# A change to a kernel

A Trainium2 kernel in Tile. Each change is traced through the code before it is run; then its result is given, and at the end why.

## The inputs

From the reference program:

~~~python
D_MODEL = 2048
BATCH = 1
SEQ = 256
DEPTH = 1
GRID_W = 64
HEAD_DIM = 128
N_HEADS = D_MODEL // HEAD_DIM
N_HEADS_NA = N_HEADS // 4
N_HEADS_DIL = N_HEADS - N_HEADS_NA
W_NA = N_HEADS_NA * HEAD_DIM
W_DIL = N_HEADS_DIL * HEAD_DIM
NA_ROWS = 8
NA_COLS = 16
NA_QCOLS = 16
NA_KCOLS = NA_QCOLS + NA_COLS
DIL_PAIRS = ((128, 1), (512, 4), (2048, 16))
D_FF = 5632
PLE_DIM = 256
ROPE_THETA = 10000.0
EPS = 1e-6
NEG = -1e30
kernel_name = "hymba_style_na_dilated_macaron_encoder"
_drawn_inputs = setup_inputs
def setup_inputs(seed: int = 0) -> dict:
    key = jax.random.key(seed)
    ks = jax.random.split(key, 24)
    D = D_MODEL
    f32 = jnp.float32
    def nrm(k, shape, scale):
        return jax.random.normal(k, shape, f32) * scale
    def gain(k):
        return 1.0 + 0.05 * jax.random.normal(k, (DEPTH, D), f32)
    return {
        "x": nrm(ks[0], (BATCH, SEQ, D), 1.0),
        "p": nrm(ks[1], (DEPTH, BATCH, SEQ, PLE_DIM), 1.0),
        "ffn1_pre_g": gain(ks[2]),
        "ffn1_w_gate": nrm(ks[3], (DEPTH, D, D_FF), D ** -0.5),
        "ffn1_w_up": nrm(ks[4], (DEPTH, D, D_FF), D ** -0.5),
        "ffn1_w_down": nrm(ks[5], (DEPTH, D_FF, D), D_FF ** -0.5),
        "ffn1_post_g": gain(ks[6]),
        "mix_pre_g": gain(ks[7]),
        "w_qkv": nrm(ks[8], (DEPTH, D, 3 * D), D ** -0.5),
        "na_rpb": nrm(ks[9], (DEPTH, N_HEADS_NA, 2 * NA_ROWS - 1, 2 * NA_COLS - 1), 0.1),
        "out_g": gain(ks[10]),
        "w_o": nrm(ks[11], (DEPTH, D, D), D ** -0.5),
        "mix_post_g": gain(ks[12]),
        "ffn2_pre_g": gain(ks[13]),
        "ffn2_w_gate": nrm(ks[14], (DEPTH, D, D_FF), D ** -0.5),
        "ffn2_w_up": nrm(ks[15], (DEPTH, D, D_FF), D ** -0.5),
        "ffn2_w_down": nrm(ks[16], (DEPTH, D_FF, D), D_FF ** -0.5),
        "ffn2_post_g": gain(ks[17]),
        "ple_pre_g": gain(ks[18]),
        "w_ple_gate": nrm(ks[19], (DEPTH, D, D), D ** -0.5),
        "w_ple_proj": nrm(ks[20], (DEPTH, PLE_DIM, D), PLE_DIM ** -0.5),
        "ple_post_g": gain(ks[21]),
    }
def setup_inputs(seed=0):
    import zlib
    import numpy as np
    out = dict(_drawn_inputs(seed))
    spreads = {}
    factors = {'ffn2_pre_g': 2.84, 'ffn2_post_g': 4.12, 'ple_pre_g': 18.896, 'ple_post_g': 3.03}
    for name, (base, spread) in spreads.items():
        noise = np.random.default_rng([zlib.crc32(name.encode()), seed]).standard_normal(out[name].shape)
        drawn = base * np.exp(spread * noise) if base else spread * noise
        out[name] = __import__('jax').numpy.asarray(drawn.astype(out[name].dtype))
    for name, factor in factors.items():
        out[name] = (out[name] * factor).astype(out[name].dtype)
    return out
~~~

## The kernel

This version passes the check below.

~~~python
from contextlib import ExitStack
import concourse.bass as bass
import concourse.tile as tile
from concourse import mybir
from concourse.masks import make_identity
from concourse._compat import with_exitstack
F32 = mybir.dt.float32
F32R = mybir.dt.float32r
AF = mybir.ActivationFunctionType
ALU = mybir.AluOpType
AX = mybir.AxisListType
PSUM = bass.MemoryType.PSUM
P = 128
D = 2048
S = 256
NT = S // P
DFF = 5632
PLE = 256
HD = 128
GW = 64
NB = 512
KB = NB // P
EPS = 1e-6
FF_GROUPS = (4, 4, 3)
SUPER = 8
MID = 3
BIG = 3.0e38
@with_exitstack
def encoder_layer(ctx: ExitStack, tc: tile.TileContext, a: dict, out: bass.AP):
    nc = tc.nc
    const = ctx.enter_context(tc.tile_pool(name="const", bufs=1))
    resid = ctx.enter_context(tc.tile_pool(name="resid", bufs=1))
    acts = ctx.enter_context(tc.tile_pool(name="acts", bufs=1))
    wpool = ctx.enter_context(tc.tile_pool(name="wpool", bufs=3))
    gpool = ctx.enter_context(tc.tile_pool(name="gpool", bufs=3))
    work = ctx.enter_context(tc.tile_pool(name="work", bufs=2))
    small = ctx.enter_context(tc.tile_pool(name="small", bufs=4))
    ps_acc = ctx.enter_context(tc.tile_pool(name="ps_acc", bufs=4, space=PSUM))
    ps_tr = ctx.enter_context(tc.tile_pool(name="ps_tr", bufs=2, space=PSUM))
    ps_o = ctx.enter_context(tc.tile_pool(name="ps_o", bufs=2, space=PSUM))
    ident = const.tile([P, P], F32, name="ident")
    make_identity(nc, ident)
    mhalf = const.tile([P, 8], F32, name="mhalf")
    nc.gpsimd.memset(mhalf, -0.5)
    def load_pairs(w, r0, nk, c0, g, piece=4):
        pairs = []
        for k0 in range(0, nk, piece):
            n = min(piece, nk - k0)
            raw = wpool.tile([P, 4, NB], F32, name="raw", bufs=3)
            rows_ = w[r0 + k0 * P : r0 + (k0 + n) * P, c0 : c0 + NB]
            raw_loads.append(nc.sync.dma_start(raw[:, :n], rows_.rearrange("(k p) n -> p k n", p=P)))
            for j in range(0, n, 2):
                wh = wpool.tile([P, 2, NB], F32R, name="wh", bufs=7)
                wl = wpool.tile([P, 2, NB], F32R, name="wl", bufs=7)
                if g is None:
                    nc.scalar.copy(wh, raw[:, j : j + 2])
                    nc.vector.tensor_tensor(wl, raw[:, j : j + 2], wh.bitcast(F32), op=ALU.subtract)
                else:
                    for i in range(min(2, n - j)):
                        k = r0 // P + k0 + j + i
                        nc.scalar.activation(wh[:, i], raw[:, j + i], AF.Copy, scale=g[:, k : k + 1])
                        nc.vector.scalar_tensor_tensor(
                            wl[:, i], raw[:, j + i], g[:, k : k + 1], wh[:, i].bitcast(F32),
                            op0=ALU.mult, op1=ALU.subtract,
                        )
                pairs.append((wh, wl))
        return pairs
    later, raw_loads = [], []
    def product(acc, lhs, w, r0, c0, g=None, first=True, last=True, steps=None, ahead=None, mid=None, jobs=True):
        nk = len(lhs)
        s0 = 0
        for n in steps or [nk % SUPER] * (nk % SUPER > 0) + [SUPER] * (nk // SUPER):
            if ahead is not None:
                ahead(s0)
            pairs = load_pairs(w, r0 + s0 * P, n, c0, g)
            for t in range(NT):
                tok = slice(t * P, (t + 1) * P)
                for k in range(n):
                    if mid is not None and t == NT - 1 and s0 + n == nk and k == n - MID:
                        mid()
                    wh, wl = pairs[k // 2]
                    xh, xl = lhs[s0 + k]
                    lead = first and s0 + k == 0
                    tail = last and s0 + k == nk - 1
                    nc.tensor.matmul(acc[t], xh[:, tok], wh[:, k % 2], start=lead, stop=False)
                    nc.tensor.matmul(acc[t], xl[:, tok], wh[:, k % 2], start=False, stop=False)
                    nc.tensor.matmul(acc[t], xh[:, tok], wl[:, k % 2], start=False, stop=tail)
            s0 += n
            if jobs:
                for job in later:
                    job()
                later.clear()
    def accs(name):
        return [ps_acc.tile([P, NB], F32, name=f"{name}{t}", tag="acc") for t in range(NT)]
    def gain(g, c0, name):
        t = gpool.tile([P, NB], F32, name=name, tag="gain")
        nc.sync.dma_start(t, bass.AP(tensor=g.tensor, offset=g.offset + c0, ap=[[0, P], [1, NB]]))
        return t
    def rsqrt_mean(v, n, scale):
        m = small.tile([P, 1], F32, name="m")
        r = small.tile([P, 1], F32, name="r", bufs=16)
        c = scale * scale
        nc.vector.tensor_reduce(m, v, axis=AX.X, op=ALU.add)
        nc.vector.tensor_scalar(m, m, c / n, c * EPS, op0=ALU.mult, op1=ALU.add)
        nc.gpsimd.tensor_tensor(r, m, mhalf[:, :1], op=ALU.pow)
        return r
    def squares(x, acc_col):
        sq = work.tile([P, NB], F32, name="sq", tag="sq")
        nc.scalar.activation(sq, x, AF.Square, accum_out=acc_col)
    def transposed_split(x, hi, lo, t):
        tr = ps_tr.tile([P, KB, P], F32, name="tr", tag="tr")
        for k in range(KB):
            nc.tensor.transpose(tr[:, k], x[:, k * P : (k + 1) * P], ident)
        tok = slice(t * P, (t + 1) * P)
        nc.scalar.copy(hi[:, :, tok], tr)
        nc.vector.tensor_tensor(lo[:, :, tok], tr, hi[:, :, tok].bitcast(F32), op=ALU.subtract)
    def new_split(pool, name, bufs):
        hi = pool.tile([P, KB, S], F32R, name=f"{name}_h", tag=f"{name}_h", bufs=bufs)
        lo = pool.tile([P, KB, S], F32R, name=f"{name}_l", tag=f"{name}_l", bufs=bufs)
        return hi, lo
    def rows(blocks):
        return [(hi[:, k], lo[:, k]) for hi, lo in blocks for k in range(KB)]
    h = resid.tile([P, NT, D], F32, name="h")
    row_g = const.tile([P, 5, D // P], F32, name="row_g")
    nc.sync.dma_start(row_g, a["row_gT"].rearrange("p (i k) -> p i k", i=5))
    xT = a["xT"].rearrange("(k p) s -> p k s", p=P)
    x_blocks = [new_split(acts, "u", D // NB) for _ in range(D // NB)]
    def load_x(k):
        if k % 2:
            return
        hi, lo = (u[:, k % KB : k % KB + 2] for u in x_blocks[k // KB])
        xb = work.tile([P, 2, S], F32, name="xb", tag="hg")
        nc.sync.dma_start(xb, xT[:, k : k + 2])
        nc.scalar.copy(hi, xb)
        nc.vector.tensor_tensor(lo, xb, hi.bitcast(F32), op=ALU.subtract)
    def load_h(k):
        t = k // KB - NT
        if t < 0:
            return
        with tc.issue_after(raw_loads[-1].ins):
            nc.sync.dma_start(h[:, t], a["x"][t * P : (t + 1) * P])
    def prenorm_factor(t):
        ss = small.tile([P, D // NB], F32, name="ssh")
        for b in range(D // NB):
            squares(h[:, t, b * NB : (b + 1) * NB], ss[:, b : b + 1])
        return rsqrt_mean(ss, D, 1.0)
    def residual(fg, ssf, scale, blocks, rs):
        blocks += [new_split(acts, "u", D // NB) for _ in range(D // NB)]
        r = []
        for b0 in range(0, D // NB, 2):
            for t in range(NT):
                if b0 == 0:
                    r.append(rsqrt_mean(ssf[t], D, scale))
                for b in range(b0, b0 + 2):
                    cols = slice(b * NB, (b + 1) * NB)
                    nc.vector.scalar_tensor_tensor(
                        h[:, t, cols], fg[:, t, cols], r[t], h[:, t, cols], op0=ALU.mult, op1=ALU.add
                    )
                    transposed_split(h[:, t, cols], *blocks[b], t)
                yield
        later.append(lambda: rs.extend(prenorm_factor(t) for t in range(NT)))
    def square_sums():
        return [small.tile([P, D // NB], F32, name="ssf") for _ in range(NT)]
    def swiglu(pool, f, ssf, res, blocks, rs, g_pre, w_gate, w_up, w_down, g_post):
        lhs = rows(blocks)
        f0 = 0
        for gi, ng in enumerate(FF_GROUPS):
            hid = []
            for nb in range(f0, f0 + ng):
                gate, up = accs("gate"), accs("up")
                gs = []
                def gate_out():
                    for t in range(NT):
                        s = pool.tile([P, NB], F32, name="sig")
                        nc.scalar.activation(s, gate[t], AF.Sigmoid, scale=rs[t])
                        y = pool.tile([P, NB], F32, name="gs", bufs=3)
                        nc.vector.scalar_tensor_tensor(
                            y, gate[t], rs[t], s, op0=ALU.mult, op1=ALU.mult
                        )
                        gs.append(y)
                if rs is None:
                    product(gate, lhs, w_gate, 0, nb * NB, g=g_pre, steps=[1, 1] + [2] * 7, ahead=load_x)
                    product(up, lhs, w_up, 0, nb * NB, g=g_pre, steps=[4] * 4, ahead=load_h)
                    rs = [prenorm_factor(t) for t in range(NT)]
                    gate_out()
                else:
                    product(gate, lhs, w_gate, 0, nb * NB, g=g_pre)
                    gate_out()
                    product(up, lhs, w_up, 0, nb * NB, g=g_pre)
                split = new_split(pool, "hid", 4)
                for t in range(NT):
                    y = pool.tile([P, NB], F32, name="hm")
                    nc.vector.scalar_tensor_tensor(y, up[t], rs[t], gs[t], op0=ALU.mult, op1=ALU.mult)
                    later.append(lambda y=y, split=split, t=t: transposed_split(y, *split, t))
                hid.append(split)
            last = gi == len(FF_GROUPS) - 1
            hrows = rows(hid)
            for b in range(D // NB):
                gp = gain(g_post, b * NB, "g_post") if last else None
                acc = accs("down")
                def down_out(t):
                    f_t = f[:, t, b * NB : (b + 1) * NB]
                    if gi == 0:
                        nc.scalar.copy(f_t, acc[t])
                    else:
                        nc.vector.tensor_tensor(f_t, f_t, acc[t], op=ALU.add)
                    if last:
                        squares(f_t, ssf[t][:, b : b + 1])
                        nc.vector.tensor_tensor(f_t, f_t, gp, op=ALU.mult)
                def mid():
                    down_out(0)
                    if last and b == D // NB - 1:
                        next(res)
                product(acc, hrows, w_down, f0 * NB, b * NB, mid=mid)
                down_out(1)
            f0 += ng
    with tc.tile_pool(name="ffn1", bufs=2) as pool:
        f = pool.tile([P, NT, D], F32, name="f", bufs=1)
        ssf, u_blocks, u_rs = square_sums(), [], []
        res = residual(f, ssf, 2.0, u_blocks, u_rs)
        swiglu(
            pool, f, ssf, res, x_blocks, None, row_g[:, 0],
            a["ffn1_w_gate"], a["ffn1_w_up"], a["ffn1_w_down"], a["ffn1_post_g"],
        )
        list(res)
    rs = u_rs
    mix = ctx.enter_context(ExitStack())
    pool = mix.enter_context(tc.tile_pool(name="mix", bufs=1))
    with ExitStack() as att:
        mconst = att.enter_context(tc.tile_pool(name="mconst", bufs=1))
        attn = att.enter_context(tc.tile_pool(name="attn", bufs=1))
        dil_bias = mconst.tile([P, NT, S], F32, name="dil_bias")
        nc.sync.dma_start(dil_bias, a["dil_bias"].rearrange("(t p) k -> p t k", p=P))
        na_mask = attn.tile([P, NT, S], F32, name="na_mask", tag="y", bufs=2)
        nc.sync.dma_start(na_mask, a["na_mask"].rearrange("(t p) k -> p t k", p=P))
        na_bias = [
            pool.tile([P, KB, S], F32, name="na_bias", tag=f"hid_{x}", bufs=4) for x in "hl"
        ]
        flip = mconst.tile([P, P], F32, name="flip")
        nc.sync.dma_start(flip, a["flip"])
        rpb = a["rpb_pad"]
        n_h, n_dr, n_dc = rpb.shape
        for t in range(NT):
            for h0 in range(0, n_h, 2):
                raw = attn.tile([P, 2, S], F32, name="na_raw", tag="pr", bufs=2)
                for j in range(2):
                    for i in range(2):
                        r = 2 * t + i
                        src = bass.AP(
                            tensor=rpb.tensor,
                            offset=rpb.offset + ((h0 + j) * n_dr + 7 - r) * n_dc,
                            ap=[[1, GW], [n_dc, S // GW], [1, GW]],
                        )
                        nc.sync.dma_start(
                            raw[i * GW : (i + 1) * GW, j].rearrange("p (a c) -> p a c", c=GW), src
                        )
                tr = ps_tr.tile([P, 2, S], F32, name="tr", tag="tr")
                nc.tensor.matmul(tr, flip, raw, start=True, stop=True)
                for j in range(2):
                    nc.vector.tensor_tensor(na_bias[t][:, h0 + j], tr[:, j], na_mask[:, t], op=ALU.add)
        rope = mconst.tile([P, NT, 2, HD], F32, name="rope")
        nc.sync.dma_start(rope, a["rope"].rearrange("(t p) c d -> p t c d", p=P))
        lhs = rows(u_blocks)
        rq = []
        def query_factor():
            for t in range(NT):
                r = small.tile([P, 1], F32, name="rq", bufs=2)
                nc.vector.tensor_scalar(r, rs[t], HD**-0.5, 0.0, op0=ALU.mult, op1=ALU.add)
                rq.append(r)
        later.append(query_factor)
        def heads_transposed(acc, fac, rotate, name):
            xT_ = attn.tile([P, KB, S], F32, name=name)
            def turn(y, t):
                tr = ps_tr.tile([P, KB, P], F32, name="tr", tag="tr")
                for k in range(KB):
                    nc.tensor.transpose(tr[:, k], y[:, k].rearrange("p a d -> p (a d)"), ident)
                nc.scalar.copy(xT_[:, :, t * P : (t + 1) * P], tr)
            for t in range(NT):
                y = attn.tile([P, KB, 2, HD // 2], F32, name="y", tag="y", bufs=2)
                src = acc[t].rearrange("p (h a d) -> p h a d", a=2, d=HD // 2)
                if rotate:
                    z = work.tile([P, KB, 2, HD // 2], F32, name="z", tag="sq")
                    cos = rope[:, t, 0].unsqueeze(1).broadcast_to([P, KB, HD])
                    nsin = rope[:, t, 1, : HD // 2].unsqueeze(1).broadcast_to([P, KB, HD // 2])
                    sin = rope[:, t, 1, HD // 2 :].unsqueeze(1).broadcast_to([P, KB, HD // 2])
                    nc.vector.scalar_tensor_tensor(
                        y.rearrange("p h a d -> p h (a d)"), acc[t].rearrange("p (h d) -> p h d", d=HD),
                        fac[t], cos, op0=ALU.mult, op1=ALU.mult,
                    )
                    nc.vector.scalar_tensor_tensor(
                        z[:, :, 0], src[:, :, 1], fac[t], nsin, op0=ALU.mult, op1=ALU.mult
                    )
                    nc.vector.scalar_tensor_tensor(
                        z[:, :, 1], src[:, :, 0], fac[t], sin, op0=ALU.mult, op1=ALU.mult
                    )
                    nc.vector.tensor_tensor(y, y, z, op=ALU.add)
                else:
                    nc.scalar.activation(y, src, AF.Copy, scale=fac[t])
                later.append(lambda y=y, t=t: turn(y, t))
            return xT_
        def attend(qT, kT, v, bias, o_split):
            for t in range(NT):
                tok = slice(t * P, (t + 1) * P)
                o = ps_o.tile([P, KB, HD], F32, name="o")
                den = small.tile([P, KB], F32, name="den")
                for h0 in range(0, KB, 2):
                    sc = ps_tr.tile([P, 2, S], F32, name="sc", tag="tr")
                    pr = attn.tile([P, 2, S], F32, name="pr", bufs=2)
                    for j in range(2):
                        hh = h0 + j
                        nc.tensor.matmul(sc[:, j], qT[:, hh, tok], kT[:, hh], start=True, stop=True)
                    for j in range(2):
                        hh = h0 + j
                        sb = attn.tile([P, S], F32, name="sb", bufs=2)
                        nmax = small.tile([P, 1], F32, name="nmax")
                        nc.vector.tensor_tensor_reduce(
                            sb, sc[:, j], bias(t, hh), -1.0, BIG,
                            op0=ALU.add, op1=ALU.min, accum_out=nmax,
                        )
                        nc.scalar.activation(
                            pr[:, j], sb, AF.Exp, bias=nmax, scale=-1.0, accum_out=den[:, hh : hh + 1]
                        )
                    pt = ps_tr.tile([P, 2, NT, P], F32, name="pt", tag="tr")
                    for j in range(2):
                        for kt in range(NT):
                            nc.tensor.transpose(pt[:, j, kt], pr[:, j, kt * P : (kt + 1) * P], ident)
                    pts = attn.tile([P, 2, NT, P], F32, name="pts", bufs=2)
                    nc.scalar.copy(pts, pt)
                    for j in range(2):
                        hh = h0 + j
                        for kt in range(NT):
                            nc.tensor.matmul(
                                o[:, hh], pts[:, j, kt], v[:, kt, hh * HD : (hh + 1) * HD],
                                start=kt == 0, stop=kt == NT - 1,
                            )
                sq = work.tile([P, KB, HD], F32, name="sq", tag="sq")
                nc.scalar.activation(sq, o, AF.Square)
                ss = small.tile([P, KB], F32, name="sso")
                nc.vector.tensor_reduce(ss, sq, axis=AX.X, op=ALU.add)
                d2 = small.tile([P, KB], F32, name="d2")
                nc.vector.scalar_tensor_tensor(d2, den, HD * EPS, den, op0=ALU.mult, op1=ALU.mult)
                nc.vector.tensor_tensor(ss, ss, d2, op=ALU.add)
                nc.vector.tensor_scalar(ss, ss, 1.0 / HD, 0.0, op0=ALU.mult, op1=ALU.add)
                ro = small.tile([P, KB], F32, name="ro")
                nc.gpsimd.tensor_tensor(ro, ss, mhalf[:, :KB], op=ALU.pow)
                on = work.tile([P, KB, HD], F32, name="on", tag="hg")
                nc.vector.tensor_tensor(
                    on, o, ro.unsqueeze(2).broadcast_to([P, KB, HD]), op=ALU.mult
                )
                on = on.rearrange("p h d -> p (h d)")
                later.append(lambda on=on, t=t: transposed_split(on, *o_split, t))
        w_na, w_dil = 4 * HD, 12 * HD
        o_blocks = []
        for g in range(4):
            if g == 0:
                c = (0, w_na, 2 * w_na)
            else:
                c = tuple(3 * w_na + i * w_dil + (g - 1) * NB for i in range(3))
            acc = accs("q")
            product(acc, lhs, a["w_qkv"], 0, c[0], g=row_g[:, 1])
            qT = heads_transposed(acc, rq, g > 0, "qT")
            acc = accs("k")
            product(acc, lhs, a["w_qkv"], 0, c[1], g=row_g[:, 1])
            kT = heads_transposed(acc, rs, g > 0, "kT")
            acc = accs("v")
            product(acc, lhs, a["w_qkv"], 0, c[2], g=row_g[:, 1])
            v = attn.tile([P, NT, NB], F32, name="v")
            for t in range(NT):
                nc.scalar.activation(v[:, t], acc[t], AF.Copy, scale=rs[t])
            o_split = new_split(pool, "hid", 4)
            if g == 0:
                bias = lambda t, hh: na_bias[t][:, hh]
            else:
                bias = lambda t, hh: dil_bias[:, t]
            attend(qT, kT, v, bias, o_split)
            o_blocks.append(o_split)
    lhs = rows(o_blocks)
    pool2 = mix.enter_context(tc.tile_pool(name="mix_f", bufs=1))
    f = pool2.tile([P, NT, D], F32, name="f")
    ssf, u_blocks, rs = square_sums(), [], []
    res = residual(f, ssf, 1.0, u_blocks, rs)
    early = 12
    def mix_out(b, acc, t, gp):
        squares(acc[t], ssf[t][:, b : b + 1])
        nc.vector.tensor_tensor(f[:, t, b * NB : (b + 1) * NB], acc[t], gp, op=ALU.mult)
    started = []
    for b in range(2):
        acc = accs("mo")
        product(acc, lhs[:early], a["w_o"], 0, b * NB, g=row_g[:, 4], last=False, jobs=b > 0)
        started.append(acc)
    for b in range(D // NB):
        gp = gain(a["mix_post_g"], b * NB, "g_post")
        acc = started[b] if b < 2 else accs("mo")
        def mid():
            mix_out(b, acc, 0, gp)
            if b == D // NB - 1:
                next(res)
        k0 = early if b < 2 else 0
        product(acc, lhs[k0:], a["w_o"], k0 * P, b * NB, g=row_g[:, 4], first=k0 == 0, mid=mid)
        mix_out(b, acc, 1, gp)
    list(res)
    mix.close()
    ffn2 = ctx.enter_context(ExitStack())
    f_pool = ffn2.enter_context(tc.tile_pool(name="f2", bufs=1, side="right"))
    p_h = work.tile([P, PLE // P, S], F32R, name="p_h", tag="hg")
    p_l = work.tile([P, PLE // P, S], F32R, name="p_l", tag="hg")
    with tc.tile_pool(name="ffn2", bufs=2) as pool:
        pT = pool.tile([P, PLE // P, S], F32, name="pT", tag="hm")
        nc.sync.dma_start(pT, a["pT"].rearrange("(k p) s -> p k s", p=P))
        nc.scalar.copy(p_h, pT)
        nc.vector.tensor_tensor(p_l, pT, p_h.bitcast(F32), op=ALU.subtract)
        f = f_pool.tile([P, NT, D], F32, name="f")
        ssf, ple_blocks, ple_rs = square_sums(), [], []
        res = residual(f, ssf, 2.0, ple_blocks, ple_rs)
        swiglu(
            pool, f, ssf, res, u_blocks, rs, row_g[:, 2],
            a["ffn2_w_gate"], a["ffn2_w_up"], a["ffn2_w_down"], a["ffn2_post_g"],
        )
    pool = ctx.enter_context(tc.tile_pool(name="ple", bufs=1))
    p_rows = [(p_h[:, k], p_l[:, k]) for k in range(PLE // P)]
    pp = []
    for b in range(D // NB):
        acc = accs("pp")
        product(acc, p_rows, a["w_ple_proj"], 0, b * NB)
        for t in range(NT):
            y = pool.tile([P, NB], F32, name="pp", bufs=NT * D // NB)
            nc.scalar.copy(y, acc[t])
            pp.append(y)
    list(res)
    ffn2.close()
    rs = ple_rs
    lhs = rows(ple_blocks)
    z = pool.tile([P, NT, D], F32, name="z")
    ssz = square_sums()
    for b in range(D // NB):
        cols = slice(b * NB, (b + 1) * NB)
        gp = gain(a["ple_post_g"], b * NB, "g_post")
        acc = accs("pg")
        product(acc, lhs, a["w_ple_gate"], 0, b * NB, g=row_g[:, 3])
        for t in range(NT):
            s = pool.tile([P, NB], F32, name="sig", bufs=2)
            nc.scalar.activation(s, acc[t], AF.Sigmoid, scale=rs[t])
            nc.vector.tensor_tensor(s, s, pp[b * NT + t], op=ALU.mult)
            squares(s, ssz[t][:, b : b + 1])
            nc.vector.tensor_tensor(z[:, t, cols], s, gp, op=ALU.mult)
    for t in range(NT):
        r = rsqrt_mean(ssz[t], D, 1.0)
        for b in range(D // NB):
            cols = slice(b * NB, (b + 1) * NB)
            nc.vector.scalar_tensor_tensor(
                z[:, t, cols], z[:, t, cols], r, h[:, t, cols], op0=ALU.mult, op1=ALU.add
            )
            nc.sync.dma_start(out[t * P : (t + 1) * P, cols], z[:, t, cols])
def _shape_constants():
    import numpy as np
    inv = np.float32(10000.0) ** (-np.arange(0, HD, 2, dtype=np.float32) / np.float32(HD))
    ang = np.arange(S, dtype=np.float32)[:, None] * inv.astype(np.float32)[None, :]
    cos, sin = np.cos(ang).astype(np.float32), np.sin(ang).astype(np.float32)
    rope = np.stack([cos, cos, -sin, sin], axis=1).reshape(S, 2, HD)
    i, j = np.arange(S)[:, None], np.arange(S)[None, :]
    count = np.zeros((S, S), np.int64)
    for window, dil in ((128, 1), (512, 4), (2048, 16)):
        reach = window // (2 * dil)
        count += ((i - j) % dil == 0) & (np.abs(i // dil - j // dil) <= reach)
    dil_bias = np.where(count > 0, np.log(np.maximum(count, 1)), -1e30).astype(np.float32)
    qc, kc = np.arange(S)[:, None] % GW, np.arange(S)[None, :] % GW
    q0 = np.clip(qc - 8, 0, GW - 16)
    na_mask = np.where((kc >= q0) & (kc < q0 + 16), 0.0, -1e30).astype(np.float32)
    p = np.arange(P)
    flip = (p[None, :] == (p // GW * GW + GW - 1 - p % GW)[:, None]).astype(np.float32)
    return {"rope": rope, "dil_bias": dil_bias, "na_mask": na_mask, "flip": flip}
_WEIGHTS = [
    "ffn1_w_gate", "ffn1_w_up", "ffn1_w_down", "w_qkv", "w_o",
    "ffn2_w_gate", "ffn2_w_up", "ffn2_w_down", "w_ple_gate", "w_ple_proj",
]
_ROW_GAINS = ["ffn1_pre_g", "mix_pre_g", "ffn2_pre_g", "ple_pre_g", "out_g"]
_GAINS = ["ffn1_post_g", "mix_post_g", "ffn2_post_g", "ple_post_g"]
def kernel(**inputs):
    import numpy as np
    import concourse.bacc as bacc
    from concourse.bass_utils import run_bass_kernel_spmd
    x = np.asarray(inputs["x"])[0]
    arrays = {
        "x": x,
        "xT": x.T,
        "pT": np.asarray(inputs["p"])[0, 0].T,
        "row_gT": np.concatenate(
            [np.asarray(inputs[n])[0].reshape(D // P, P).T for n in _ROW_GAINS], axis=1
        ),
        "rpb_pad": np.pad(np.asarray(inputs["na_rpb"])[0], ((0, 0), (0, 0), (48, 48))),
    }
    for name in _WEIGHTS + _GAINS:
        arrays[name] = np.asarray(inputs[name])[0]
    arrays.update(_shape_constants())
    arrays = {k: np.ascontiguousarray(v) for k, v in arrays.items()}
    nc = bacc.Bacc("TRN2", target_bir_lowering=False, num_devices=1)
    aps = {
        k: nc.dram_tensor(f"in_{k}", v.shape, mybir.dt.from_np(v.dtype), kind="ExternalInput").ap()
        for k, v in arrays.items()
    }
    out = nc.dram_tensor("out", (S, D), F32, kind="ExternalOutput").ap()
    with tile.TileContext(nc) as tc:
        encoder_layer(tc, aps, out)
    r = run_bass_kernel_spmd(nc, [{f"in_{k}": v for k, v in arrays.items()}], core_ids=[0])
    return r.results[0]["out"].reshape(1, S, D)
~~~

## The check

Each version is built for the chip and then run in the instruction-level simulator with its race detector on. The run must end, and the outputs must be finite and agree with the reference within bounds. A version can fail by a data race, a semaphore race, a deadlock, NaN or inf, wrong values, a read of memory that it has not written, or a refusal by the build. The simulator fills memory that was never written with NaN and refuses most reads of bytes that still belong to an earlier tile. Tile gives a tile its slot at its first write; tiles of one tag take their slots in the order in which the code first writes them, while other ready work may be reordered; a deadlock over slots is found when the kernel is built. The race detector takes semaphore waits and drains, with what follows from them, as order. Queue order serves between TensorE's matmuls and transposes, except in the row-tile case below; on another engine it does not order a compute instruction's write after an earlier compute instruction's read, whatever the distance. It also counts as data races, when nothing orders them, two engines on one PSUM bank and 32-partition quadrant, reads included; two matmuls from different row tiles of one tiling mode into one bank and quadrant; and two Pool instructions in which different Q7 cores both read or both write the same 16 partitions, the cores being counted from each operand's start partition. A wait on an engine's compute instruction covers its earlier compute instructions. Most reads of SBUF or PSUM bytes last written under another tensor's name are refused, padding included.

## Change 1, to the kernel above

~~~diff
--- before.py
+++ after.py
@@ -23,7 +23,7 @@
 EPS = 1e-6
 FF_GROUPS = (4, 4, 3)
 SUPER = 8
-MID = 3
+MID = 5
 BIG = 3.0e38
 @with_exitstack
 def encoder_layer(ctx: ExitStack, tc: tile.TileContext, a: dict, out: bass.AP):
~~~

### Trace

1. The diff has one hunk: `MID = 3` becomes `MID = 5`. The constant is used only in `k == n - MID` inside `product`, which decides when `mid()` runs. The sites passing `mid=` are the down projection in `swiglu` (PSUM tag "acc", `f`, `ssf`) and the second pass over `w_o` (tag "acc", the mix `f`, `ssf`). Shapes, tags and semaphores are not edited.

2. The condition in full is `mid is not None and t == NT - 1 and s0 + n == nk and k == n - MID`, with k from 0 to n-1. It fires once if the last step has n >= MID, and never if n < MID. The step list is `[nk % SUPER] * (nk % SUPER > 0) + [SUPER] * (nk // SUPER)`.

3. Down projection, first group: ng=4, nk=16, steps [8, 8]. In the last step n=8, so `mid` fires at t=1, k=3, where it was k=5. Last group: ng=3, nk=12, steps [4, 8]. The last step is again n=8, and it fires at k=3. Each of the four trips over b calls `down_out(0)` once, then `down_out(1)`.

4. Does the earlier call read `acc[0]` before it is complete? `mid` runs at t=1, after all k of t=0 in the last step, so the matmul with `stop=tail` for `acc[0]` is already issued. `acc[0]` and `acc[1]` are separate tiles [128, 512] fp32 of 2048 bytes, one bank each. VectorE or ScalarE reading `acc[0]` while TensorE writes `acc[1]` touches different banks, and Tile puts the wait on the matmul. That site closes.

5. With `next(res)` inside `mid` at b=3 of the last group, the transposes of token tile 0 for its first two column blocks are emitted before the last five k of `acc[1]` instead of the last three. They write `ps_tr` banks, tag "tr", two slots, freed by the copy and subtract that follow each transpose block. `residual` reads `ssf[0]` with columns 0..3 already written by `down_out(0)`. No cycle arises from this: those copies need nothing from the unfinished `acc[1]`.

6. Output projection, b=2 and 3: `k0 = early if b < 2 else 0` gives k0=0, nk=16, steps [8, 8], and `mid` fires at k=3. Here `mix_out(b, acc, 0, gp)` writes `ssf[0][:, 2:3]` and `[:, 3:4]`, and `f[:, 0, 1024:2048]`.

7. Output projection, b=0 and 1: k0=12, so `lhs[k0:]` has 4 rows. nk=4, `nk % SUPER` is 4, `nk // SUPER` is 0, steps [4]. The test becomes k == 4 - 5 = -1. k takes 0, 1, 2, 3, so `mid()` is never called. With MID=3 it was called at k=1.

8. Is there any other caller of `mix_out(b, acc, 0, gp)`? After `product` the loop calls only `mix_out(b, acc, 1, gp)`. The early loop over b in range(2) passes no `mid` and only appends to `started`. So for token tile 0, `ssf[0][:, 0:2]` and `f[:, 0, 0:1024]` have no writer.

9. Who reads them? At b=3, `mid` calls `next(res)`. For t=0 that runs `rsqrt_mean(ssf[t], D, scale)`, whose `tensor_reduce(m, v, ...)` takes all four columns, two of them unwritten. Then b=0 and 1 run `scalar_tensor_tensor(h[:, t, cols], fg[:, t, cols], r[t], ...)` over `f[:, 0, 0:512]` and `[:, 0, 512:1024]`.

10. What do those bytes hold? `ssf` is of pool `small`, bufs=4. ffn1 used two tiles of this tag, so the mix tile sits either in a slot never written, or in one last written as the ffn1 `ssf`. The first holds NaN from never-written memory; the second is another tile's data, which is refused. The mix `f` comes from pool `mix_f`, opened after `mconst` and `attn` closed, so its bytes may overlap theirs. Either way the reads lack a write under that name.

11. Could the missing reads of `acc[0]` for b=0,1 stall the build first? Those two tiles have only matmul accessors, so release becomes easier. No slot cycle comes from it.

12. Weighing: steps 7 to 9 hold on every schedule, since the call is dropped while tracing. The first effect is the read of `ssf[0]` columns 0 and 1, then half of a row of `f`. Forecast: a read of unwritten or foreign bytes; the runner-up is that it surfaces as NaN from the filled memory.

Verdict before the run: it reads memory that it has not written, or goes out of bounds (chance of passing: 2 in 100).

### Result

The version read memory that it had not written, or went out of bounds.

~~~text
RuntimeError: Attempt to read data for sbuf tensor ssf_8205 (id: 1281) accessed memory that's partially uninitialized
~~~

## Trying a fix

Steps 7 to 9 found this fault: the message's `ssf_8205`, "partially uninitialized", fits `ssf[0]` with columns 0 and 1 missing. A repair must make `mid()` run once in a four-row last step too; clamping the test inside `product` serves every caller and keeps `MID = 5`.

~~~diff
--- before.py
+++ after.py
@@ -77,5 +77,5 @@
                 tok = slice(t * P, (t + 1) * P)
                 for k in range(n):
-                    if mid is not None and t == NT - 1 and s0 + n == nk and k == n - MID:
+                    if mid is not None and t == NT - 1 and s0 + n == nk and k == max(n - MID, 0):
                         mid()
                     wh, wl = pairs[k // 2]
~~~

With n = 4 the call comes at t = 1, k = 0, after the last matmul into `acc[0]` and before this call's first into `acc[1]`, so `ssf[0]` and `f[:, 0]` get all their columns. Steps of 8 still fire at k = 3. The remaining risk is the earlier transposes of `next(res)` over the two "tr" slots; they need nothing from the unfinished `acc[1]`, so a pass is likely. Chance of passing: 95 in 100.

The patched version passed the check.

The run confirms that with the clamp the version passes in the simulator; the patched version was not run on a chip. The patch cures the fault: the dropped calls are traced again, with no order added beyond theirs. It gives up a little of the change, since the four-row passes have four k left after `mid()` instead of five. Setting `early = 11` would leave five rows there, so a repair need not serve a four-row last step, as the text before the patch has it; that was not tried.

## Why change 1 failed

A callback that alone writes data that is read later must fire on every step list its callers can produce; a test for equality with an index below zero drops it silently while the code is traced. The rule comes from the code, and the refusal of the read from the message. Before the change, `MID = 3` was below the shortest last step, 4. A chip would give wrong values (not run): by the code, token tile 0's factor would be computed partly from leftover bytes, and the leftover bytes in half of its `f` would be scaled by that factor and added into `h`.

The trace in hindsight. The forecast was right. Steps 7 to 9 decided it and hold: the test that no k meets, the missing second caller, and the four-column reduce that failed. The result settles the doubt in steps 10 and 12: the message speaks of partly uninitialized data, not of another tile's bytes and not of NaN. Step 10's remark that the mix `f` may overlap closed pools rests on slot addresses that are not shown, and was not needed. The patched version's pass agrees with steps 4 and 5, that an earlier `mid()` is harmless.

To carry over. When a constant picks the loop index at which a callback fires, compare it with the shortest last step of every caller that passes the callback, and check who else writes what the callback writes.
